# A change to a kernel

A Trainium2 kernel in Tile. Each change is traced through the code before it is run; then its result is given, and at the end why.

## The inputs

From the reference program:

~~~python
D_MODEL = 1024
BATCH = 1
SEQ = 1024
DEPTH = 1
GRID_W = 64
CTX_LEN = 256
D_BRANCH = D_MODEL // 2
NA_HEAD_DIM = 64
NA_HEADS = D_BRANCH // NA_HEAD_DIM
WIN_ROWS = 8
WIN_COLS = 16
Q_COLS = 16
BAND_COLS = min(Q_COLS + WIN_COLS, GRID_W)
SHORT_CONV_W = 3
CONF_CONV_W = 31
N_BRANCH = 3
EPS = 1e-6
NEG_INF = -1e30
A_Q = 0 * D_BRANCH
A_K = 1 * D_BRANCH
A_V = 2 * D_BRANCH
A_Z = 3 * D_BRANCH
B_B = 4 * D_BRANCH
B_C = 5 * D_BRANCH
B_V = 6 * D_BRANCH
B_Z = 7 * D_BRANCH
C_GLU = 8 * D_BRANCH
C_Z = 10 * D_BRANCH
GATES = 11 * D_BRANCH
D_IN = GATES + N_BRANCH * D_MODEL
kernel_name = 'hybrid_na_shortconv_conformer_dit'
_drawn_inputs = setup_inputs
def setup_inputs(seed: int = 0) -> dict:
    key = jax.random.key(seed)
    ks = jax.random.split(key, 20)
    def nrm(k, shape, scale):
        return jax.random.normal(k, shape, jnp.float32) * scale
    return {
        'x': nrm(ks[0], (BATCH, SEQ, D_MODEL), 1.0),
        'c': nrm(ks[1], (BATCH, D_MODEL), 1.0),
        'ctx': nrm(ks[2], (BATCH, CTX_LEN, D_MODEL), 1.0),
        'c_ctx': nrm(ks[3], (D_MODEL,), 1.0),
        'norm_g': 1.0 + nrm(ks[4], (DEPTH, D_MODEL), 0.05),
        'w_ada': nrm(ks[5], (DEPTH, D_MODEL, 3 * D_MODEL), D_MODEL ** -0.5),
        'b_ada': nrm(ks[6], (DEPTH, 3 * D_MODEL), 0.02),
        'w_in': nrm(ks[7], (DEPTH, D_MODEL, D_IN), D_MODEL ** -0.5),
        'q_norm_g': 1.0 + nrm(ks[8], (DEPTH, NA_HEAD_DIM), 0.05),
        'k_norm_g': 1.0 + nrm(ks[9], (DEPTH, NA_HEAD_DIM), 0.05),
        'rpb': nrm(ks[10], (DEPTH, NA_HEADS, 2 * WIN_ROWS - 1, 2 * WIN_COLS - 1), 0.1),
        'conv_short_w': nrm(ks[11], (DEPTH, SHORT_CONV_W, D_BRANCH), SHORT_CONV_W ** -0.5),
        'conv_conf_w': nrm(ks[12], (DEPTH, CONF_CONV_W, D_BRANCH), CONF_CONV_W ** -0.5),
        'conv_conf_b': nrm(ks[13], (DEPTH, D_BRANCH), 0.02),
        'ln_conf_g': 1.0 + nrm(ks[14], (DEPTH, D_BRANCH), 0.05),
        'ln_conf_b': nrm(ks[15], (DEPTH, D_BRANCH), 0.02),
        'w_out_a': nrm(ks[16], (DEPTH, D_BRANCH, D_MODEL), D_BRANCH ** -0.5),
        'w_out_b': nrm(ks[17], (DEPTH, D_BRANCH, D_MODEL), D_BRANCH ** -0.5),
        'w_out_c': nrm(ks[18], (DEPTH, D_BRANCH, D_MODEL), D_BRANCH ** -0.5),
        'w_o': nrm(ks[19], (DEPTH, D_MODEL, D_MODEL), D_MODEL ** -0.5),
    }
def setup_inputs(seed=0):
    import zlib
    import numpy as np
    out = dict(_drawn_inputs(seed))
    spreads = {}
    factors = {'ctx': 3.369,
     'q_norm_g': 8.0,
     'k_norm_g': 8.0,
     'rpb': 49.503,
     'conv_conf_b': 8.0,
     'ln_conf_g': 7.172,
     'ln_conf_b': 27.228}
    for name, (base, spread) in spreads.items():
        noise = np.random.default_rng([zlib.crc32(name.encode()), seed]).standard_normal(out[name].shape)
        drawn = base * np.exp(spread * noise) if base else spread * noise
        out[name] = __import__('jax').numpy.asarray(drawn.astype(out[name].dtype))
    for name, factor in factors.items():
        out[name] = (out[name] * factor).astype(out[name].dtype)
    return out
~~~

## The kernel

This version passes the check below.

~~~python
from contextlib import ExitStack
import concourse.bass as bass
import concourse.tile as tile
from concourse import mybir
from concourse._compat import with_exitstack
from concourse.masks import make_identity
F32 = mybir.dt.float32
F32R = mybir.dt.float32r
BF16 = mybir.dt.bfloat16
AF = mybir.ActivationFunctionType
ALU = mybir.AluOpType
AX = mybir.AxisListType
PSUM = bass.MemoryType.PSUM
DRAM = bass.MemoryType.DRAM
P = 128
D = 1024
KT = 8
S = 1024
L = 256
EPS = 1e-6
HD = 64
IMG_W = 48
TYPE_OFF = (0, 288, 672)
MASK_N = 960
MASK_PAD = 1024
WARM = 10
NT = 2
ROWS = 14
LAG = 3
EARLY = 6
RAW1 = 6
CTX_AT = (8, 3, 3, 3)
ZB_AHEAD = 3
LO_POOL, LO_POOL2, W_POOL = (7,), (4, 5, 6, 7), (0, 1, 2, 4, 5, 6)
CTX_ROWS = {0: 1, 1: 2, 2: 3, 3: 4, 4: 5, 5: 6, 6: 7, 7: 7}
@with_exitstack
def tile_hybrid(ctx: ExitStack, tc, x, xT, cx, cond, crow, ng, w_ada, b_ada, wqkv, wz,
                wout, wo, qg, kg, rpbs, mask, cs, cf, cfb, lng, lnb, out):
    nc = tc.nc
    pe, act, dve, pool = nc.tensor, nc.scalar, nc.vector, nc.gpsimd
    cst = ctx.enter_context(tc.tile_pool(name="cst", bufs=1))
    hp_pool = ctx.enter_context(tc.tile_pool(name="hT", bufs=1))
    wp = ctx.enter_context(tc.tile_pool(name="w", bufs=9))
    dram = ctx.enter_context(tc.tile_pool(name="dram", bufs=1, space=DRAM))
    mctx = ExitStack()
    ps_m = mctx.enter_context(tc.tile_pool(name="ps_m", bufs=2, space=PSUM))
    ps_q = mctx.enter_context(tc.tile_pool(name="ps_q", bufs=1, space=PSUM))
    cst.tile([P, 56], F32, name="pad0")
    ident = cst.tile([P, P], F32, name="ident")
    make_identity(nc, ident)
    ones = cst.tile([P, P], F32, name="ones")
    pool.memset(ones, 1.0)
    half_neg = cst.tile([P, 8], F32, name="half_neg")
    pool.memset(half_neg, -0.5)
    def const(src, shape, name):
        t = cst.tile(shape, F32, name=name)
        nc.sync.dma_start(t, src)
        return t
    def rsqrt_mean(dst, ss, n, k):
        pool.tensor_scalar(out=dst, in0=ss, scalar1=1.0 / n, scalar2=EPS, op0=ALU.mult, op1=ALU.add)
        pool.tensor_tensor(out=dst, in0=dst, in1=half_neg[:, :k], op=ALU.pow)
    def split_chunk(src, n, lo_eng, raw=None):
        if raw is None:
            raw = wp.tile([P, 384], F32, tag="wr", name="wr", bufs=3)
            nc.sync.dma_start(raw[:, :n], src)
        hi = wp.tile([P, 384], F32R, tag="wh", name="wh")
        act.copy(hi[:, :n], raw[:, :n])
        lo = wp.tile([P, 384], F32R, tag="wl", name="wl")
        state["lo"] = lo_eng.tensor_tensor(out=lo[:, :n], in0=raw[:, :n], in1=hi[:, :n].bitcast(F32), op=ALU.subtract)
        return hi, lo
    def load_w(src, kts, lo_eng):
        parts = []
        for k0 in range(0, kts, 3):
            n = min(3, kts - k0)
            hi, lo = split_chunk(src[:, k0 * P : (k0 + n) * P], n * P, lo_eng)
            for i in range(n):
                parts.append((hi[:, i * P : (i + 1) * P], lo[:, i * P : (i + 1) * P]))
        return parts
    def mm3(ps, terms):
        n = len(terms)
        for i, (ah, al, bh, bl) in enumerate(terms):
            pe.matmul(ps, ah, bh, start=i == 0, stop=False)
            pe.matmul(ps, ah, bl, start=False, stop=False)
            pe.matmul(ps, al, bh, start=False, stop=i == n - 1)
    def qkv_weights(hp):
        return [split_chunk(wqkv[hp, :, k * 384 : (k + 1) * 384], 384, (dve, pool)[k % 2]) for k in range(KT)]
    vd = [dram.tile([S, P], F32, name=f"vd{i}") for i in range(4)]
    yad = [dram.tile([P, S], F32, name=f"yad{i}") for i in range(4)]
    ud = [dram.tile([P, S], F32, name=f"ud{i}") for i in range(4)]
    zad = [dram.tile([P, S], F32, name=f"zad{i}") for i in range(4)]
    zbd = [dram.tile([P, S], F32, name=f"zbd{i}") for i in range(ZB_AHEAD)]
    ZA, BG, CG, BV, BZ, CA, CGL, CZ, GT = 0, 4, 8, 12, 16, 20, 24, 28, 32
    B512 = [slice(0, 512), slice(512, 1024)]
    state = {}
    qg8 = cst.tile([P, 1], F32, name="qg8")
    kgn = cst.tile([P, 1], F32, name="kgn")
    def qkv(hp, w=None, cts=None, first=(), psc=None, mid=None):
        w = w or qkv_weights(hp)
        qT = a1.tile([P, S], F32, tag="qT", name="qT")
        kT = a1.tile([P, 8, P], F32, tag="kT", name="kT")
        kcT = a1.tile([P, L], F32, tag="kcT", name="kcT")
        tms = []
        def image(ts):
            for t in ts:
                sl = slice(t * P, (t + 1) * P)
                if t < len(first):
                    ps = first[t]
                else:
                    ps = ps_m.tile([P, 512], F32, tag="m", name="ps")
                    mm3(ps[:, :384], [(hcols(0, k, sl), hcols(1, k, sl), w[k][0], w[k][1]) for k in range(KT)])
                tm = a1.tile([P, 256], F32, tag="tm", name="tm", bufs=5)
                raw = a1.tile([P, 384], F32, tag="raw", name="raw", bufs=3)
                act.copy(raw, ps[:, :384])
                norm(raw[:, :256], tm, 4)
                nc.scalar.dma_start(vd[hp][sl, :], raw[:, 256:])
                tms.append(tm)
                if t % 4 == 3:
                    hf = t // 4
                    ps = ps_q.tile([P, 512], F32, tag="q", name="psq")
                    v = ps.rearrange("p (b r c) -> p r b c", b=4, r=8, c=16)
                    for i in range(4):
                        pe.transpose(out=v[:, 2 * i : 2 * i + 2], in_=tms[i][:, :P], identity=ident)
                    act.activation(qT[:, hf * 512 : hf * 512 + 512], ps, AF.Identity, scale=qg8)
                    ps = ps_q.tile([P, 512], F32, tag="q", name="psk")
                    v = ps.rearrange("p (j r c) -> p r j c", j=8, r=8, c=8)
                    for i in range(4):
                        pe.transpose(out=v[:, 2 * i : 2 * i + 2], in_=tms[i][:, P:], identity=ident)
                    act.activation(kT[:, :, hf * HD : hf * HD + HD], ps.rearrange("p (j n) -> p j n", j=8), AF.Identity, scale=kgn)
                    tms.clear()
        def values():
            vb = a1.tile([P, 8, P], F32, tag="vb", name="vb")
            vsrc = vd[hp].rearrange("(r j c) d -> j r c d", r=16, j=8, c=8)
            for j in range(8):
                nc.sync.dma_start(vb[:, j, :], vsrc[j])
            return vb
        def context():
            vc = [a1.tile([P, 2, P], F32R, tag=f"vc{h}", name="vc") for h in range(2)]
            pc = psc or [ps_m.tile([P, 512], F32, tag="m", name="psc"), ps_q.tile([P, 512], F32, tag="q", name="psc")]
            for k in range(KT):
                if cts:
                    cht = cts[k // 2][:, k % 2]
                else:
                    cht = a1.tile([P, 2 * L], F32R, tag="cht", name="cht", bufs=4)
                    nc.sync.dma_start(cht.bitcast(F32), chd[k])
                wh, wl = w[k][0][:, 128:384], w[k][1][:, 128:384]
                for t in range(2):
                    o = pc[t][:, :256]
                    a, b = cht[:, t * P : t * P + P], cht[:, L + t * P : L + t * P + P]
                    pe.matmul(o, a, wh, start=k == 0, stop=False)
                    pe.matmul(o, a, wl, start=False, stop=False)
                    pe.matmul(o, b, wh, start=False, stop=k == KT - 1)
            pst_ = ps_q.tile([P, 512], F32, tag="q", name="pskc")
            for t in range(2):
                tm = a1.tile([P, 256], F32, tag="tm", name="tmc", bufs=5)
                raw = a1.tile([P, 384], F32, tag="raw", name="rawc", bufs=3)
                act.copy(raw[:, :256], pc[t][:, :256])
                norm(raw[:, :P], tm[:, :P], 2)
                pe.transpose(out=pst_[:, t * P : (t + 1) * P], in_=tm[:, :P], identity=ident)
                for h in range(2):
                    hs = slice(h * HD, h * HD + HD)
                    hi, lo = vc[h][:, t, hs], vc[h][:, t, HD - h * HD : P - h * HD]
                    src = raw[:, P + h * HD : P + h * HD + HD]
                    act.copy(hi, src)
                    pool.tensor_tensor(out=lo, in0=src, in1=hi.bitcast(F32), op=ALU.subtract)
            act.activation(kcT, pst_[:, :L], AF.Identity, scale=kgn)
            return vc
        if mid:
            image(range(8))
            mid()
            vc = context()
        else:
            image(range(CTX_AT[hp]))
            vc = context()
            image(range(CTX_AT[hp], 8))
        vb = values()
        state[hp] = (qT, kT, kcT, vb, vc)
    def norm(ps, dst, n):
        sq = a1.tile([P, 256], F32, tag="sqh", name="sqh", bufs=1)
        act.activation(sq[:, : n * HD], ps, AF.Square)
        ss = cst.tile([P, 4], F32, tag="ssh", name="ssh", bufs=3)
        dve.tensor_reduce(out=ss[:, :n], in_=sq[:, : n * HD].rearrange("p (h d) -> p h d", d=HD), axis=AX.X, op=ALU.add)
        rsqrt_mean(ss[:, :n], ss[:, :n], HD, n)
        dve.tensor_tensor(out=dst.rearrange("p (h d) -> p h d", d=HD), in0=ps.rearrange("p (h d) -> p h d", d=HD),
                          in1=ss[:, :n].rearrange("p (h o) -> p h o", o=1).broadcast_to([P, n, HD]), op=ALU.mult)
    hlf = [[hp_pool.tile([P, 2, 512], F32R, name=f"ha{k}") for k in range(KT)]]
    def hcols(part, k, sl):
        o = sl.start // 512
        return hlf[o][k][:, part, sl.start - o * 512 : sl.stop - o * 512]
    rp = ctx.enter_context(tc.tile_pool(name="rp", bufs=6, side="right"))
    chd = dram.tile([KT, P, 2 * L], F32, name="chd")
    def tmp(name="tmp"):
        return rp.tile([P, 512], F32, tag="tmp", name=name)
    a1ctx = ExitStack()
    a1 = a1ctx.enter_context(tc.tile_pool(name="a1", bufs=1))
    A_t = cst.tile([P, KT, 2], F32, name="A_t")
    B_t = cst.tile([P, KT, 2], F32, name="B_t")
    def glu(i, load=None):
        for _ in glu_steps(i, load):
            pass
    def glu_steps(i, load=None):
        sg = []
        load = load or (lambda src: load_w(src, KT, pool))
        w = load(wz[CGL + i])
        for b in range(2):
            ps = ps_m.tile([P, 512], F32, tag="m", name="gps")
            mm3(ps, [(w[k][0], w[k][1], hcols(0, k, B512[b]), hcols(1, k, B512[b])) for k in range(KT)])
            t = tmp("flt")
            act.activation(t, ps, AF.Sigmoid)
            sg.append(t)
        yield
        w = load(wz[CA + i])
        for b in range(2):
            ps = ps_m.tile([P, 512], F32, tag="m", name="aps")
            mm3(ps, [(w[k][0], w[k][1], hcols(0, k, B512[b]), hcols(1, k, B512[b])) for k in range(KT)])
            dve.tensor_tensor(out=sg[b], in0=ps, in1=sg[b], op=ALU.mult)
            nc.sync.dma_start(ud[i][:, B512[b]], sg[b])
    with tc.tile_pool(name="st", bufs=1) as st, tc.tile_pool(name="ps_t", bufs=1, space=PSUM) as pst:
        zr = rp.tile([P, 512], F32R, tag="tmp", name="zr")
        dve.tensor_copy(zr, half_neg[:, 0:1].broadcast_to([P, 512]))
        warm = pst.tile([P, 512], F32, tag="t", name="warm", bufs=NT)
        for i in range(WARM):
            pe.matmul(warm, zr[:, :P], zr, start=True, stop=True)
        def row4k(name, dt=F32):
            return st.tile([P, D], dt, tag="row", name=name, bufs=ROWS)
        def four(t):
            return t.rearrange("p (a b n) -> p a b n", a=2, b=2)
        def two(t):
            return t.rearrange("p (a n) -> p a n", a=2)
        cond_t = const(cond, [P, KT, 2], "cond_t")
        sig = cst.tile([P, KT, 2], F32, name="sig")
        act.activation(sig, cond_t, AF.Sigmoid)
        dve.tensor_tensor(out=cond_t, in0=cond_t, in1=sig, op=ALU.mult)
        def silu_rows(i):
            r = row4k("sc1") if i else st.tile([P, D], F32, name="sc")
            for h in range(2):
                ps = pst.tile([P, 512], F32, tag="t", name="c_ps", bufs=NT)
                for k in range(4):
                    pe.transpose(out=ps[:, k * P : k * P + P], in_=cond_t[:, 4 * h + k, i : i + 1].broadcast_to([P, P]), identity=ident)
                if i:
                    act.copy(r[:, B512[h]], ps)
                else:
                    dve.tensor_copy(r[:, B512[h]], ps)
            return four(r)
        def load_w_ada(k):
            ws = []
            for j in (1, 0):
                w = four(hp_pool.tile([P, D], F32, tag=f"hb{7 - 2 * k - j}", name="wada") if 2 * k + j < EARLY else row4k("wada"))
                nc.sync.dma_start(w, four(w_ada[j, k]))
                ws.append(w)
            return ws
        def load_x(src, t, x_):
            nc.sync.dma_start(x_, four(src[t * P : (t + 1) * P, :]))
            return x_
        def normed(xt, eng=dve):
            sq = st.tile([P, 2, 2, 256], BF16, tag="sq", name="sq")
            ss = st.tile([P, 1], F32, tag="ss", name="ss", bufs=2)
            act.activation(sq, xt, AF.Square, accum_out=ss)
            rs = st.tile([P, 1], F32, tag="rs", name="rs", bufs=2)
            rsqrt_mean(rs, ss, D, 1)
            eng.tensor_scalar(out=xt, in0=xt, scalar1=rs, scalar2=None, op0=ALU.mult)
            return xt
        def modulated(k, tiles, i, hi, lo, on=act, sub=dve):
            n = len(tiles) * P
            pt = pst.tile([P, 512], F32, tag="t", name="xT_ps", bufs=NT)
            for j, xt in enumerate(tiles):
                pe.transpose(out=pt[:, j * P : (j + 1) * P], in_=xt[:, k // 4, k % 4 // 2, k % 2 * P : k % 2 * P + P], identity=ident)
            a, b = A_t[:, k, i : i + 1], B_t[:, k, i : i + 1]
            act.activation(hi, pt[:, :n], AF.Identity, bias=b, scale=a)
            xh = st.tile([P, 512], F32, tag="xh", name="xh", bufs=3)
            if on is act:
                act.activation(xh[:, :n], pt[:, :n], AF.Identity, bias=b, scale=a)
            else:
                dve.tensor_scalar(out=xh[:, :n], in0=pt[:, :n], scalar1=a, scalar2=b, op0=ALU.mult, op1=ALU.add)
            sub.tensor_tensor(out=lo, in0=xh[:, :n], in1=hi.bitcast(F32), op=ALU.subtract)
        sc = silu_rows(0)
        ng_t = const(ng, [P, KT], "ng_t")
        b_t = const(b_ada, [P, 24], "b_t")
        b1 = cst.tile([P, KT], F32, name="b1")
        pool.tensor_scalar(out=b1, in0=b_t[:, 8:16], scalar1=1.0, scalar2=None, op0=ALU.add)
        x0 = [load_x(x, t, four(a1.tile([P, D], F32, tag=("qT", "kT", "vb")[t], name="xt")) if t < 3 else four(row4k("xt"))) for t in range(4)]
        wa = [load_w_ada(0)]
        scx = silu_rows(1)
        first = [ps_m.tile([P, 512], F32, tag="m", name="ps") for t in range(2)]
        first += [pst.tile([P, 512], F32, tag="k", name="ps", bufs=3) for t in range(3)]
        first.append(ps_q.tile([P, 512], F32, tag="q", name="ps"))
        dx = st.tile([P, KT, 2], F32, name="dx")
        w0 = []
        def image_ada(k):
            junk = st.tile([P, 2, 2, 256], BF16, tag="junk", name="junk", bufs=1)
            da = st.tile([P, 2], F32, tag="da", name="da", bufs=2)
            for j in range(2):
                dve.scalar_tensor_tensor(out=junk, in0=wa[k][j], scalar=1.0, in1=sc, op0=ALU.mult, op1=ALU.mult,
                                         accum_out=da[:, j : j + 1])
            dve.tensor_scalar(out=A_t[:, k, 0:1], in0=da[:, 0:1], scalar1=b1[:, k : k + 1], scalar2=ng_t[:, k : k + 1], op0=ALU.add, op1=ALU.mult)
            state["ada"] = dve.tensor_scalar(out=B_t[:, k, 0:1], in0=da[:, 1:2], scalar1=b_t[:, k : k + 1], scalar2=None, op0=ALU.add)
        def ctx_ada(i):
            k, j = i // 2, i % 2
            w, d = wa[k][j], dx[:, k, j : j + 1]
            if i not in CTX_ROWS:
                junk = st.tile([P, 2, 2, 256], BF16, tag="junk", name="junk", bufs=1)
                dve.scalar_tensor_tensor(out=junk, in0=w, scalar=1.0, in1=scx, op0=ALU.mult, op1=ALU.mult, accum_out=d)
            else:
                pool.tensor_tensor(out=w, in0=w, in1=scx, op=ALU.mult)
                sq = st.tile([P, 2, 2, 256], BF16, tag="sq", name="sq")
                act.activation(sq, w, AF.Identity, accum_out=d)
        image_ada(0)
        for xt in x0:
            normed(xt)
        x1, lo_ins = [], []
        def outer(k, ts):
            for t in ts:
                o, sl = first[t][:, :384], slice(t * P, t * P + P)
                pe.matmul(o, hcols(0, k, sl), w0[k][0], start=k == 0, stop=False)
                pe.matmul(o, hcols(0, k, sl), w0[k][1], start=False, stop=False)
                pe.matmul(o, hcols(1, k, sl), w0[k][0], start=False, stop=k == KT - 1)
        hlf.append([])
        def second(k):
            hlf[1].append(hp_pool.tile([P, 2, 512], F32R, tag=f"hb{k}", name=f"hb{k}"))
            modulated(k, x1, 0, hcols(0, k, slice(512, 768)), hcols(1, k, slice(512, 768)), act, (dve, pool)[k in LO_POOL2])
            outer(k, (4, 5))
        for k in range(KT):
            raw = tmp("wraw")[:, :384]
            nc.sync.dma_start(raw, wqkv[0, :, k * 384 : k * 384 + 384])
            w0.append(split_chunk(None, 384, (dve, pool)[k in W_POOL], raw))
            if k:
                wa.append(load_w_ada(k))
                image_ada(k)
            modulated(k, x0, 0, hcols(0, k, B512[0]), hcols(1, k, B512[0]), act, (dve, pool)[k in LO_POOL])
            outer(k, range(4))
            lo_ins.append(state["lo"].ins)
            with tc.issue_after(lo_ins[-1]):
                for i in range(2 * KT):
                    if CTX_ROWS.get(i) == k:
                        ctx_ada(i)
            if k == 1:
                x1 += [normed(load_x(x, t, four(row4k("xt")))) for t in (4, 5)]
            if k >= LAG:
                second(k - LAG)
        for k in range(KT - LAG, KT):
            second(k)
        with tc.issue_after(state["ada"].ins):
            for i in range(2 * KT):
                if i not in CTX_ROWS:
                    ctx_ada(i)
        qg_t = const(qg, [P, 1], "qg_t")
        kg_t = const(kg, [P, 1], "kg_t")
        dve.tensor_scalar(out=qg8, in0=qg_t, scalar1=HD ** -0.5, scalar2=None, op0=ALU.mult)
        dve.tensor_scalar(out=kgn, in0=kg_t, scalar1=-1.0, scalar2=None, op0=ALU.mult)
        def rest_image():
            x1 = [normed(load_x(x, t, four(row4k("xt")))) for t in (6, 7)]
            for k in range(KT):
                modulated(k, x1, 0, hcols(0, k, slice(768, S)), hcols(1, k, slice(768, S)), (act, dve)[k % 4 > 0])
        rest_image()
        xc = [normed(load_x(cx, t, four(row4k("xt"))), (dve, pool)[t]) for t in range(2)]
        pool.tensor_tensor(out=A_t[:, :, 1], in0=dx[:, :, 0], in1=b1, op=ALU.add)
        pool.tensor_tensor(out=A_t[:, :, 1], in0=A_t[:, :, 1], in1=ng_t, op=ALU.mult)
        pool.tensor_tensor(out=B_t[:, :, 1], in0=dx[:, :, 1], in1=b_t[:, :8], op=ALU.add)
        ch0 = []
        def load_rows(src):
            hi, lo = row4k("ghi", F32R), row4k("glo", F32R)
            for o in range(0, D, 384):
                sl = slice(o, min(o + 384, D))
                raw = wp.tile([P, 384], F32, tag="wr", name="wr", bufs=3)
                n = sl.stop - o
                nc.sync.dma_start(raw[:, :n], src[:, sl])
                act.copy(hi[:, sl], raw[:, :n])
                dve.tensor_tensor(out=lo[:, sl], in0=raw[:, :n], in1=hi[:, sl].bitcast(F32), op=ALU.subtract)
            return [(hi[:, k * P : k * P + P], lo[:, k * P : k * P + P]) for k in range(KT)]
        def context_h():
            for k in range(0, KT, 2):
                c = two(row4k("ch0", F32R))
                for i in range(2):
                    modulated(k + i, xc, 1, c[:, i, :L], c[:, i, L:], dve, pool)
                nc.sync.dma_start(chd[k : k + 2].rearrange("k p n -> p k n"), c.bitcast(F32))
                ch0.append(c)
        def middle():
            g = glu_steps(0, load_rows)
            for c in (0, 1, 0):
                context_h() if c else next(g, None)
        w1raw = []
        for k in range(0, RAW1, 2):
            r = row4k("w1raw")
            nc.sync.dma_start(r[:, :768], wqkv[1, :, k * 384 : k * 384 + 768])
            w1raw += [r[:, :384], r[:, 384:768]]
        qkv(0, w0, ch0, first, [pst.tile([P, 512], F32, tag="k", name="psc", bufs=3) for _ in range(2)], middle)
        w1 = [split_chunk(wqkv[1, :, k * 384 : k * 384 + 384], 384, (dve, pool)[k % 2], w1raw[k] if k < RAW1 else None)
              for k in range(KT)]
    with tc.tile_pool(name="at", bufs=1, reuse_waits="tile") as at, \
            tc.tile_pool(name="ps_s", bufs=1, space=PSUM) as ps_s, \
            tc.tile_pool(name="ps_p", bufs=2, space=PSUM) as ps_p:
        mk = []
        mka = at.tile([P, 2, MASK_PAD], BF16, name="mka")
        for hf in range(2):
            m = mka[:, hf]
            for i in range(3):
                o, n = TYPE_OFF[i], (288, 384, 288)[i]
                mt_ = tmp("mt_")
                nc.sync.dma_start(mt_[:, :n], mask[hf, :, o : o + n])
                act.copy(m[:, o : o + n], mt_[:, :n])
            mk.append(m)
        qlz = []
        for h in range(2):
            t = at.tile([P, S], F32R, name=f"qlz{h}")
            pool.memset(t[HD - h * HD : P - h * HD].bitcast(F32), 0.0)
            qlz.append(t)
        pbuf = []
        for i in range(4):
            t = at.tile([P, 768], F32, name=f"pbuf{i}")
            pad = t[:, :512].rearrange("p (j m) -> p j m", j=4)
            pool.memset(pad[:, :, 96:] if i % 2 == 0 else pad[:, :, :32], 0.0)
            pbuf.append(t)
        def stacks(hp, h):
            qT, kT, kcT, vb, vc = state[hp]
            hs = slice(h * HD, h * HD + HD)
            os = slice(HD - h * HD, P - h * HD)
            qd = at.tile([P, S], F32R, tag=f"qd{h}", name="qd")
            ql = qlz[h]
            ks = at.tile([P, 8, P], F32R, tag=f"ks{h}", name="ks")
            kc = at.tile([P, L], F32R, tag=f"kc{h}", name="kc")
            vs = at.tile([P, 8, P], F32R, tag=f"vs{h}", name="vs")
            dve.tensor_copy(qd[hs], qT[hs])
            dve.tensor_copy(qd[os], qT[hs])
            dve.tensor_tensor(out=ql[hs], in0=qT[hs], in1=qd[hs].bitcast(F32), op=ALU.subtract)
            act.copy(kc[hs], kcT[hs])
            dve.tensor_tensor(out=kc[os], in0=kcT[hs], in1=kc[hs].bitcast(F32), op=ALU.subtract)
            act.copy(ks[hs], kT[hs])
            dve.tensor_tensor(out=ks[os], in0=kT[hs], in1=ks[hs].bitcast(F32), op=ALU.subtract)
            act.copy(vs[:, :, hs], vb[:, :, hs])
            pool.tensor_tensor(out=vs[:, :, os], in0=vb[:, :, hs], in1=vs[:, :, hs].bitcast(F32), op=ALU.subtract)
            return qd, ql, ks, kc, vs, vc[h]
        def attend(hp):
            ya = at.tile([P, 16, 64], F32, tag="ya", name="ya", bufs=1)
            for h in range(2):
                head = 2 * hp + h
                qd, ql, ks, kc, vs, vc = stacks(hp, h)
                hs = slice(h * HD, h * HD + HD)
                os = slice(HD - h * HD, P - h * HD)
                vt = []
                for hf in range(2):
                    v = at.tile([P, 12, IMG_W], F32, tag="vimg", name="vimg", bufs=2)
                    nc.sync.dma_start(v, rpbs[head, :, 4 - 4 * hf : 16 - 4 * hf])
                    vt.append(v)
                for cb in range(4):
                    j0, j1 = max(0, 2 * cb - 1), min(8, 2 * cb + 3)
                    n = j1 - j0
                    ty = (0, 1, 1, 2)[cb]
                    jj = j0 - (2 * cb - 1)
                    pts = []
                    for hf in range(2):
                        bias = at.tile([P, 384], F32, tag="bias", name="bias", bufs=3)
                        bv = bias[:, : n * 96].rearrange("p (j r c) -> p j r c", j=n, r=12)
                        iv = vt[hf][:, :, jj * 8 : (jj + n) * 8].rearrange("p r (j c) -> p j r c", j=n)
                        mv = mk[hf][:, TYPE_OFF[ty] : TYPE_OFF[ty] + n * 96].rearrange("p (j r c) -> p j r c", j=n, r=12)
                        pool.tensor_tensor(out=bv, in0=mv, in1=iv, op=ALU.subtract)
                        sl = ps_s.tile([P, 512], F32, tag="sl", name="sl")
                        sc = ps_s.tile([P, 512], F32, tag="sc", name="sc")
                        qs = slice(hf * 512 + cb * P, hf * 512 + cb * P + P)
                        rs = slice(hf * 32, hf * 32 + 96)
                        slv = sl[:, : n * 96].rearrange("p (j m) -> p j m", j=n)
                        pe.matmul(sc[:, :L], qd[:, qs], kc, start=True, stop=False)
                        pe.matmul(sc[:, :L], ql[:, qs], kc, start=False, stop=True)
                        pe.matmul(slv, qd[:, qs], ks[:, j0:j1, rs], start=True, stop=False)
                        pe.matmul(slv, ql[:, qs], ks[:, j0:j1, rs], start=False, stop=True)
                        mn = cst.tile([P, 4], F32, tag="mn", name="mn", bufs=4)
                        dve.tensor_reduce(out=mn[:, 0:1], in_=sc[:, :L], axis=AX.X, op=ALU.min)
                        pt = pbuf[(cb % 2) * 2 + hf]
                        pl = pt[:, :512].rearrange("p (j m) -> p j m", j=4)[:, :n, rs]
                        dve.tensor_tensor_reduce(pl, slv, bias[:, : n * 96].rearrange("p (j m) -> p j m", j=n),
                                                 1.0, mn[:, 0:1], ALU.add, ALU.min, mn[:, 1:2])
                        act.activation(pt[:, 512:768], sc[:, :L], AF.Exp, bias=mn[:, 1:2], scale=-1.0, accum_out=mn[:, 2:3])
                        act.activation(pl, pl, AF.Exp, bias=mn[:, 1:2], scale=-1.0, accum_out=mn[:, 3:4])
                        dve.tensor_tensor(out=mn[:, 0:1], in0=mn[:, 2:3], in1=mn[:, 3:4], op=ALU.add)
                        dve.reciprocal(out=mn[:, 0:1], in_=mn[:, 0:1])
                        dve.tensor_scalar(out=pl, in0=pl, scalar1=mn[:, 0:1], scalar2=None, op0=ALU.mult)
                        dve.tensor_scalar(out=pt[:, 512:768], in0=pt[:, 512:768], scalar1=mn[:, 0:1], scalar2=None, op0=ALU.mult)
                        pts.append(pt)
                    chunks = [(c * P, vs[:, j0 + c, :]) for c in range(n)] + [(512 + t * P, vc[:, t, :]) for t in range(2)]
                    py = ps_s.tile([P, 512], F32, tag="py", name="py")
                    for g in range(0, n + 2, 2):
                        m = min(2, n + 2 - g)
                        pp = ps_p.tile([P, 512], F32, tag="pp", name="pp")
                        for c in range(m):
                            o = chunks[g + c][0]
                            for hf in range(2):
                                pe.transpose(out=pp[:, c * 256 + hf * P : c * 256 + hf * P + P],
                                             in_=pts[hf][:, o : o + P], identity=ident)
                        ph = at.tile([P, 512], F32R, tag="ph", name="ph", bufs=3)
                        act.copy(ph[:, : m * 256], pp[:, : m * 256])
                        plo = at.tile([P, 512], F32R, tag="plo", name="plo", bufs=3)
                        dve.tensor_tensor(out=plo[:, : m * 256], in0=pp[:, : m * 256], in1=ph[:, : m * 256].bitcast(F32), op=ALU.subtract)
                        for c in range(m):
                            a = chunks[g + c][1]
                            cs_ = slice(c * 256, c * 256 + 256)
                            pe.matmul(py[:, :256], a, ph[:, cs_], start=g + c == 0, stop=False)
                            pe.matmul(py[:, :256], a, plo[:, cs_], start=False, stop=g + c == n + 1)
                    yl = at.tile([P, 256], F32, tag="yl", name="yl", bufs=2)
                    act.copy(yl[hs], py[os, :256])
                    dve.tensor_tensor(out=ya[hs, :, cb * 16 : cb * 16 + 16],
                                      in0=py[hs, :256].rearrange("p (r c) -> p r c", c=16),
                                      in1=yl[hs].rearrange("p (r c) -> p r c", c=16), op=ALU.add)
            nc.sync.dma_start(yad[hp], ya.rearrange("p r c -> p (r c)"))
        def silu_out(ct, dst):
            w = load_w(wz[ct], KT, pool)
            for b in range(2):
                ps = ps_m.tile([P, 512], F32, tag="m", name="zaps")
                mm3(ps, [(w[k][0], w[k][1], hcols(0, k, B512[b]), hcols(1, k, B512[b])) for k in range(KT)])
                t = tmp("flt")
                act.activation(t, ps, AF.Sigmoid)
                dve.tensor_tensor(out=t, in0=ps, in1=t, op=ALU.mult)
                nc.sync.dma_start(dst[:, B512[b]], t)
        for hp in range(4):
            attend(hp)
            if hp < 3:
                qkv(hp + 1, w1 if hp == 0 else None)
            if hp < 3:
                glu(hp + 1)
        for i in range(4):
            silu_out(ZA + i, zad[i])
        for i in range(ZB_AHEAD):
            silu_out(BZ + i, zbd[i])
        ahead = {}
        for dm in range(2):
            w = load_w(wz[GT + KT + dm], KT, pool)
            ahead[1, dm] = []
            for b in range(2):
                ps = ps_m.tile([P, 512], F32, tag="m", name="gps")
                mm3(ps, [(w[k][0], w[k][1], hcols(0, k, B512[b]), hcols(1, k, B512[b])) for k in range(KT)])
                t = tmp("gsig")
                act.activation(t, ps, AF.Sigmoid)
                ahead[1, dm].append(t)
    mctx.close()
    a1ctx.close()
    bp = ctx.enter_context(tc.tile_pool(name="bp", bufs=1, reuse_waits="tile"))
    ps_x = ctx.enter_context(tc.tile_pool(name="ps_x", bufs=6, space=PSUM, reuse_waits="tile"))
    ps_l = ctx.enter_context(tc.tile_pool(name="ps_l", bufs=2, space=PSUM, reuse_waits="tile"))
    cnt = [0]
    def zproj(ct):
        w = load_w(wz[ct], KT, pool if ct % 2 else dve)
        banks = []
        for b in range(2):
            ps = ps_x.tile([P, 512], F32, tag="x", name="zps")
            sl = slice(b * 512, b * 512 + 512)
            mm3(ps, [(w[k][0], w[k][1], hcols(0, k, sl), hcols(1, k, sl)) for k in range(KT)])
            banks.append(ps)
        return banks
    def silu(ps):
        t = tmp("sg")
        act.activation(t, ps, AF.Sigmoid)
        dve.tensor_tensor(out=t, in0=ps, in1=t, op=ALU.mult)
        return t
    def split(hi, lo, src, eng):
        act.copy(hi, src)
        eng.tensor_tensor(out=lo, in0=src, in1=hi.bitcast(F32), op=ALU.subtract)
    def big(name, n=S, dt=F32):
        return bp.tile([P, n], dt, tag="big", name=name, bufs=24)
    def ytile(name):
        return big(name, dt=F32R)
    cf_t = const(cf, [P, 4, 31], "cf_t")
    cfb_t = const(cfb, [P, 4], "cfb_t")
    lng_t = const(lng, [P, 4], "lng_t")
    lnb_t = const(lnb, [P, 4], "lnb_t")
    cs_t = const(cs, [P, 4, 3], "cs_t")
    cst.tile([P, 16], F32, name="pad1")
    onesr = cst.tile([P, P], F32R, name="onesr")
    cst.tile([P, 112], F32, name="pad2")
    act.copy(onesr, ones)
    cv = []
    def conv_steps():
        for i in range(4):
            u = big("upad", 1056)
            pool.memset(u[:, 0:15], 0.0)
            pool.memset(u[:, 1039:1056], 0.0)
            nc.sync.dma_start(u[:, 15:1039], ud[i])
            y = big(f"cv{i}")
            cv.append(y)
            dve.tensor_scalar(out=y, in0=u[:, 0:S], scalar1=cf_t[:, i, 0:1], scalar2=cfb_t[:, i : i + 1], op0=ALU.mult, op1=ALU.add)
            yield
            for j in range(1, 31):
                dve.scalar_tensor_tensor(out=y, in0=u[:, j : j + S], scalar=cf_t[:, i, j : j + 1], in1=y, op0=ALU.mult, op1=ALU.add)
                yield
    conv = conv_steps()
    def conv_step(n):
        for _ in range(n):
            next(conv, None)
    gate = cst.tile([P, KT], F32, name="gate")
    cr = big("cr")
    nc.sync.dma_start(cr, crow[0:1, :].broadcast_to([P, D]))
    crs = big("crs")
    act.activation(crs, cr, AF.Sigmoid)
    pool.tensor_tensor(out=crs, in0=crs, in1=cr, op=ALU.mult)
    for k in range(KT):
        gw = big("gw")
        nc.sync.dma_start(gw, w_ada[2, k])
        dve.tensor_tensor_reduce(gw, gw, crs, 1.0, 0.0, ALU.mult, ALU.add, gate[:, k : k + 1])
    dve.tensor_tensor(out=gate, in0=gate, in1=b_t[:, 16:24], op=ALU.add)
    mt = [None] * KT
    mfin = []
    def merge(br, ys):
        for dm in range(KT):
            gs = ahead.get((br, dm))
            if gs is None:
                g = zproj(GT + br * KT + dm)
            w = load_w(wout[br, dm], 4, dve if dm % 2 else pool)
            if br == 1:
                mt[dm] = big("mt")
                conv_step(8)
            if gs is None:
                gs = []
                for b in range(2):
                    t = tmp("gsig")
                    act.activation(t, g[b], AF.Sigmoid)
                    gs.append(t)
            for b in range(2):
                sl = B512[b]
                ps = ps_x.tile([P, 512], F32, tag="x", name="ops")
                mm3(ps, [(w[k][0], w[k][1], ys[k][0][:, sl], ys[k][1][:, sl]) for k in range(4)])
                if br == 1:
                    dve.tensor_tensor(out=mt[dm][:, sl], in0=ps, in1=gs[b], op=ALU.mult)
                else:
                    dve.tensor_tensor(out=gs[b], in0=ps, in1=gs[b], op=ALU.mult)
                    (pool if br == 0 else dve).tensor_tensor(out=mt[dm][:, sl], in0=mt[dm][:, sl], in1=gs[b], op=ALU.add)
            if br == 2:
                mh = big("mh", dt=F32R)
                ml = big("ml", dt=F32R)
                for b in range(2):
                    split(mh[:, B512[b]], ml[:, B512[b]], mt[dm][:, B512[b]], dve)
                mfin.append((mh, ml))
    yb_s = []
    for i in range(4):
        u = big("bu", 1026)
        pool.memset(u[:, 0:1], 0.0)
        pool.memset(u[:, 1025:1026], 0.0)
        conv_step(4)
        c = zproj(CG + i)
        cc = []
        for b in range(2):
            t = tmp("cg")
            act.copy(t, c[b])
            cc.append(t)
        conv_step(4)
        v = zproj(BV + i)
        for b in range(2):
            dve.tensor_tensor(out=u[:, 1 + b * 512 : 513 + b * 512], in0=v[b], in1=cc[b], op=ALU.mult)
        y = big("by")
        dve.tensor_scalar(out=y, in0=u[:, 0:S], scalar1=cs_t[:, i, 0:1], scalar2=None, op0=ALU.mult)
        for j in (1, 2):
            dve.scalar_tensor_tensor(out=y, in0=u[:, j : j + S], scalar=cs_t[:, i, j : j + 1], in1=y, op0=ALU.mult, op1=ALU.add)
        conv_step(4)
        g = zproj(BG + i)
        for b in range(2):
            dve.tensor_tensor(out=y[:, B512[b]], in0=g[b], in1=y[:, B512[b]], op=ALU.mult)
        conv_step(4)
        if i >= ZB_AHEAD:
            z = zproj(BZ + i)
        yh, yl_ = ytile("ybh"), ytile("ybl")
        for b in range(2):
            if i < ZB_AHEAD:
                t = tmp("zb")
                nc.sync.dma_start(t, zbd[i][:, B512[b]])
            else:
                t = silu(z[b])
            pool.tensor_tensor(out=t, in0=t, in1=y[:, B512[b]], op=ALU.mult)
            split(yh[:, B512[b]], yl_[:, B512[b]], t, dve)
        yb_s.append((yh, yl_))
    merge(1, yb_s)
    conv_step(200)
    def ltmp(name):
        return bp.tile([P, 512], F32, tag="ltmp", name=name, bufs=2)
    def col_sums(src_fn):
        res = []
        for b in range(2):
            ps = ps_l.tile([P, 512], F32, tag="l", name="sums")
            for i in range(4):
                s = src_fn(i, b)
                hi = bp.tile([P, 512], F32R, tag="lnh", name="lnh", bufs=2)
                lo = bp.tile([P, 512], F32R, tag="lnl", name="lnl", bufs=2)
                split(hi, lo, s, dve)
                pe.matmul(ps, onesr, hi, start=i == 0, stop=False)
                pe.matmul(ps, onesr, lo, start=False, stop=i == 3)
            res.append(ps)
        return res
    sums = col_sums(lambda i, b: cv[i][:, B512[b]])
    for b in range(2):
        for i in range(4):
            dve.scalar_tensor_tensor(out=cv[i][:, B512[b]], in0=sums[b], scalar=-1.0 / 512, in1=cv[i][:, B512[b]], op0=ALU.mult, op1=ALU.add)
    def square(i, b):
        t = ltmp("sq")
        act.activation(t, cv[i][:, B512[b]], AF.Square)
        return t
    sums = col_sums(square)
    var = cst.tile([P, KT], F32, name="var")
    for b in range(2):
        for t in range(4):
            j = ltmp("junk")
            dve.tensor_tensor_reduce(j[:, :P], sums[b][:, t * P : (t + 1) * P], ident, 1.0, 0.0, ALU.mult, ALU.add,
                                     var[:, b * 4 + t : b * 4 + t + 1])
    rsqrt_mean(var, var, 512, KT)
    for b in range(2):
        ps = ps_l.tile([P, 512], F32, tag="l", name="rstd")
        for t in range(4):
            j = ltmp("diag")
            dve.tensor_scalar(out=j[:, :P], in0=ident, scalar1=var[:, b * 4 + t : b * 4 + t + 1], scalar2=None, op0=ALU.mult)
            pe.matmul(ps[:, t * P : (t + 1) * P], ones, j[:, :P], start=True, stop=True)
        for i in range(4):
            c = cv[i][:, B512[b]]
            dve.tensor_tensor(out=c, in0=ps, in1=c, op=ALU.mult)
            dve.tensor_scalar(out=c, in0=c, scalar1=lng_t[:, i : i + 1], scalar2=lnb_t[:, i : i + 1], op0=ALU.mult, op1=ALU.add)
            t = ltmp("lsg")
            act.activation(t, c, AF.Sigmoid)
            pool.tensor_tensor(out=c, in0=c, in1=t, op=ALU.mult)
    ya_s = []
    for i in range(4):
        ya, za_ = big("yain"), big("zain")
        nc.sync.dma_start(ya, yad[i])
        nc.sync.dma_start(za_, zad[i])
        yh, yl_ = ytile("yah"), ytile("yal")
        for b in range(2):
            pool.tensor_tensor(out=ya[:, B512[b]], in0=za_[:, B512[b]], in1=ya[:, B512[b]], op=ALU.mult)
            split(yh[:, B512[b]], yl_[:, B512[b]], ya[:, B512[b]], dve)
        ya_s.append((yh, yl_))
    merge(0, ya_s)
    ys = []
    for i in range(4):
        z = zproj(CZ + i)
        yh, yl_ = ytile("ych"), ytile("ycl")
        for b in range(2):
            t = silu(z[b])
            pool.tensor_tensor(out=t, in0=t, in1=cv[i][:, B512[b]], op=ALU.mult)
            split(yh[:, B512[b]], yl_[:, B512[b]], t, dve)
        ys.append((yh, yl_))
    merge(2, ys)
    for dm in range(KT):
        w = load_w(wo[dm], KT, pool if dm % 2 else dve)
        xr = big("xr")
        nc.sync.dma_start(xr, xT[dm])
        for b in range(2):
            ps = ps_x.tile([P, 512], F32, tag="x", name="fin")
            sl = B512[b]
            mm3(ps, [(w[k][0], w[k][1], mfin[k][0][:, sl], mfin[k][1][:, sl]) for k in range(KT)])
            o = tmp("o")
            dve.scalar_tensor_tensor(out=o, in0=ps, scalar=gate[:, dm : dm + 1], in1=xr[:, sl], op0=ALU.mult, op1=ALU.add)
            nc.sync.dma_start(out[dm, :, sl], o)
def _mask():
    import numpy as np
    m = np.zeros((2, P, MASK_N), np.float32)
    for hf in range(2):
        for ty, cb in enumerate((0, 1, 3)):
            j0, j1 = max(0, 2 * cb - 1), min(8, 2 * cb + 3)
            r = np.arange(8)[:, None] + 8 * hf
            kr = np.arange(12)[None, :] + 4 * hf
            rs = np.clip(r - 4, 0, 8)
            okr = (kr >= rs) & (kr < rs + 8)
            c = np.arange(16)[:, None] + 16 * cb
            kc = np.arange(j0 * 8, j1 * 8)[None, :]
            st = np.clip(c - 8, 0, 48)
            okc = ((kc >= st) & (kc < st + 16)).reshape(16, j1 - j0, 8)
            ok = okr[:, None, None, :, None] & okc[None, :, :, None, :]
            n = (j1 - j0) * 96
            m[hf, :, TYPE_OFF[ty] : TYPE_OFF[ty] + n] = np.where(ok, 0.0, 1e30).reshape(P, n)
    return m
def arrays(i):
    import numpy as np
    a = {n: np.asarray(v) for n, v in i.items()}
    c = np.ascontiguousarray
    w_in, w_ada = a["w_in"][0], a["w_ada"][0]
    x = a["x"][0]
    rp = np.pad(a["rpb"][0], ((0, 0), (4, 5), (8, 9)))
    sh, sr, sc = rp.strides
    rp = np.lib.stride_tricks.as_strided(rp[:, 7:, 15:], (8, 8, 16, 16, IMG_W), (sh, -sr, -sc, sr, sc))
    return {
        "x": c(x),
        "xT": c(x.T).reshape(KT, P, S),
        "cx": c(a["ctx"][0]),
        "cond": c(np.stack([a["c"][0], a["c_ctx"]], -1).reshape(KT, P, 2).transpose(1, 0, 2)),
        "crow": c(a["c"].reshape(1, D)),
        "ng": c(a["norm_g"][0].reshape(KT, P).T),
        "w_ada": c(w_ada.T).reshape(3, KT, P, D),
        "b_ada": c(a["b_ada"][0].reshape(24, P).T),
        "wqkv": c(w_in[:, :1536].reshape(KT, P, 3, 4, P).transpose(3, 1, 0, 2, 4)).reshape(4, P, KT * 384),
        "wz": c(w_in[:, 1536:].reshape(KT, P, 56, P).transpose(2, 1, 0, 3)).reshape(56, P, D),
        "wout": c(np.stack([a[n][0] for n in ("w_out_a", "w_out_b", "w_out_c")])
                  .reshape(3, 4, P, KT, P).transpose(0, 3, 2, 1, 4)).reshape(3, KT, P, 512),
        "wo": c(a["w_o"][0].reshape(KT, P, KT, P).transpose(2, 1, 0, 3)).reshape(KT, P, D),
        "qg": c(np.tile(a["q_norm_g"][0], 2).reshape(P, 1)),
        "kg": c(np.tile(a["k_norm_g"][0], 2).reshape(P, 1)),
        "rpbs": c(rp).reshape(8, P, 16, IMG_W),
        "mask": _mask(),
        "cs": c(a["conv_short_w"][0].reshape(3, 4, P).transpose(2, 1, 0)),
        "cf": c(a["conv_conf_w"][0].reshape(31, 4, P).transpose(2, 1, 0)),
        "cfb": c(a["conv_conf_b"][0].reshape(4, P).T),
        "lng": c(a["ln_conf_g"][0].reshape(4, P).T),
        "lnb": c(a["ln_conf_b"][0].reshape(4, P).T),
    }
def build(ins):
    import concourse.bacc as bacc
    nc = bacc.Bacc("TRN2", target_bir_lowering=False, num_devices=1, dynamic_dma_scratch_size=1024)
    aps = {n: nc.dram_tensor(f"in_{n}", v.shape, F32, kind="ExternalInput").ap() for n, v in ins.items()}
    out = nc.dram_tensor("out_0", (KT, P, S), F32, kind="ExternalOutput").ap()
    with tile.TileContext(nc, schedule_with_timeline_sim=True) as tc:
        tile_hybrid(tc, **aps, out=out)
    return nc
def kernel(**inputs):
    from concourse.bass_utils import run_bass_kernel_spmd
    import numpy as np
    ins = arrays(inputs)
    nc = build(ins)
    r = run_bass_kernel_spmd(nc, [{f"in_{n}": v for n, v in ins.items()}], core_ids=[0])
    return np.ascontiguousarray(r.results[0]["out_0"].reshape(D, S).T).reshape(1, S, D)
~~~

## The check

Each version is built for the chip and then run in the instruction-level simulator with its race detector on. The run must end, and the outputs must be finite and agree with the reference within bounds. A version can fail by a data race, a semaphore race, a deadlock, NaN or inf, wrong values, a read of memory that it has not written, or a refusal by the build. The simulator fills memory that was never written with NaN and refuses most reads of bytes that still belong to an earlier tile. Tile gives a tile its slot at its first write; tiles of one tag take their slots in the order in which the code first writes them, while other ready work may be reordered; a deadlock over slots is found when the kernel is built.

## Change 1, to the kernel above

~~~diff
--- before.py
+++ after.py
@@ -552,7 +552,7 @@
         act.copy(hi, src)
         eng.tensor_tensor(out=lo, in0=src, in1=hi.bitcast(F32), op=ALU.subtract)
     def big(name, n=S, dt=F32):
-        return bp.tile([P, n], dt, tag="big", name=name, bufs=24)
+        return bp.tile([P, n], dt, tag="big", name=name, bufs=22)
     def ytile(name):
         return big(name, dt=F32R)
     cf_t = const(cf, [P, 4, 31], "cf_t")
@@ -567,7 +567,7 @@
     cv = []
     def conv_steps():
         for i in range(4):
-            u = big("upad", 1056)
+            u = bp.tile([P, 1152], F32, tag="u", name="upad", bufs=2)
             pool.memset(u[:, 0:15], 0.0)
             pool.memset(u[:, 1039:1056], 0.0)
             nc.sync.dma_start(u[:, 15:1039], ud[i])
@@ -627,7 +627,7 @@
                 mfin.append((mh, ml))
     yb_s = []
     for i in range(4):
-        u = big("bu", 1026)
+        u = bp.tile([P, 1152], F32, tag="u", name="bu", bufs=2)
         pool.memset(u[:, 0:1], 0.0)
         pool.memset(u[:, 1025:1026], 0.0)
         conv_step(4)
~~~

### Trace

1. Hunks.
 - `big`: tag "big" in pool `bp` goes from 24 slots to 22.
 - `upad`: leaves "big" for a new tag "u", 1152 fp32 wide, 2 slots.
 - `bu`: moves to the same tag "u". No index, PSUM bank or hand-written semaphore changes.

2. Space. Before, the widest "big" tile was 1056 fp32 = 4224 B, so 24 slots took 101376 B. Now "big" is at most 1024 fp32: 22 × 4096 = 90112 B, plus 2 × 4608 = 9216 B for "u", giving 99328 B. That is 2048 B less in the same pool, so no new pressure arises.

3. Bytes of `u`. `upad` writes 0:15, 15:1039 and 1039:1056. The last tap j=30 reads 30:1054, inside the written part. `bu` writes 0, 1:513, 513:1025 and 1025. Tap 2 reads 2:1026. Columns up to 1151 are never read, so no NaN enters.

4. Can tag "u" jam on two slots? `conv_steps` yields 31 times per channel, and each i of the `bu` loop takes 4×4 = 16 steps.
 - i=0: bu0 takes one slot, upad0 the other at step 1.
 - i=1: bu1 needs bu0 gone; its last read is tap j=2 of i=0, earlier in the code. Step 32 opens upad1, after the taps of bu1 and the last tap of upad0 (step 31).
 - i=2: bu2 is beside upad1. i=3: bu3 replaces bu2. Step 63 opens upad2 after upad1's last tap (step 62) and bu3's taps.
 - merge(1): step 94, in dm=3, opens upad3 after upad2's last tap.
 At most two are live at once, and each release lies earlier in the code. Only the overlap shrinks.

5. Is "big" enough up to merge(0)? The gate part holds `cr`, `crs` and passing `gw` tiles, few at a time. After the `bu` loop: cv0..cv2 and 8 yb tiles, 11. By the end of merge(1): 4 cv + 8 mt + 8 yb = 20. In the `ya_s` loop at i=3: 4 cv + 8 mt + 6 earlier yah/yal + yain, zain, yah, yal = 22, exactly full. The earlier yain/zain have finished their splits. It fits.

6. merge(2). Before it: 8 mt + 8 ych/ycl. At dm, before mt[dm] dies, the count is (8−dm) + 8 + 2(dm+1) = 18 + dm. dm=0 gives 18, dm=4 gives 22, dm=5 gives 23, dm=6 gives 24. At dm=7 the ys tiles have had their last `mm3` before mh, so 1 + 16 = 17. Code order thus wants 24, the old number; with 22, ml5 finds no slot when its turn comes. Held are mt5..mt7, 8 ys, 10 mfin and mh5 = 22.

7. Is that a cycle? ml5 needs one release. mt5 waits on ml5 itself, mt6 and mt7 on later splits, mfin on the final loop. The ys tiles wait only on the matmuls of dm=6 and dm=7. Those need `zproj`, `load_w`, "x" banks, tmp tiles and `ys`; none needs ml5 or mh6. At dm=6 the gs tiles are freed by the add into mt6, and banks by the sigmoid and the multiply, all without a new "big" tile. dm=7 runs the same way. Its last `mm3` frees 8 slots, then ml5, mh6, ml6, mh7 and ml7 follow in tag order. First writes within a tag are held in order, but this other work is ready and may go ahead of the blocked subtract.

8. Does the scheduler really pass a blocked first write? The printed code answers. In the first phase wada (k=2, j=1) sits in tag `hb2`, one slot. `second(2)` at k=5 first writes the new hb2, yet `CTX_ROWS` has 5: 6, so `ctx_ada(5)`, the old tile's last reader, comes at k=6, later in the code. The base builds, so later work did overtake a first write blocked on a slot. There, one of two "t" banks stays held; in merge(2) the blocked ml5 holds no bank or tmp.

9. Final loop: mfin 16 + `xr` from 22 slots leaves 6 for xr. Data ordering across the moved tiles comes from Tile's tracked releases. The `ud[i]` DMA and its write in `glu_steps` are untouched, and the memsets on Pool and the DMA fill disjoint columns of a tracked tile.

10. Weighing. The riskiest point is the first write of ml5 at dm=5, one slot short in code order. It closes through the ys reads in `mm3(ps, [... ys[k][0] ...])` of dm=6 and 7, which need nothing from ml5. What remains is a build deadlock if the scheduler will not run that far ahead. Values do not change. The forecast is a pass, with deadlock as the alternative.

Verdict before the run: it passes the check (chance of passing: 75 in 100).

### Result

The version passed the check.

## Why change 1 passed

A near version deadlocked:

~~~text
DeadlockException: Deadlock detected!
Tile yal_8556 (needed by I-8559, InstTensorTensor from kernel.py::553) is waiting for a slot of tag 'big' of pool 'bp' (bufs=20); all of that tag's slots are held by cv0_6415, cv1_6898, cv2_7396, cv3_7790, mt_7493, mt_7542, mt_7659, mt_7780, mt_7906, mt_8027, mt_8148, mt_8269, yah_8519, yah_8531, yah_8543, yah_8555, yain_8551, yal_8520, yal_8532, yal_8544.
Tile zps_8923 (needed by I-8924, InstMatmult from kernel.py::82) is waiting for a slot of tag 'x' of pool 'ps_x' (bufs=6); all of that tag's slots are held by ops_8647, ops_8662, ops_8761, ops_8776, ops_8875, ops_8890.
[cut]
~~~

From that version to this one:

~~~diff
--- before.py
+++ after.py
@@ -553,5 +553,5 @@
         eng.tensor_tensor(out=lo, in0=src, in1=hi.bitcast(F32), op=ALU.subtract)
     def big(name, n=S, dt=F32):
-        return bp.tile([P, n], dt, tag="big", name=name, bufs=20)
+        return bp.tile([P, n], dt, tag="big", name=name, bufs=22)
     def ytile(name):
         return big(name, dt=F32R)
@@ -568,5 +568,5 @@
     def conv_steps():
         for i in range(4):
-            u = bp.tile([P, 1152], F32, tag="u", name="upad", bufs=4)
+            u = bp.tile([P, 1152], F32, tag="u", name="upad", bufs=2)
             pool.memset(u[:, 0:15], 0.0)
             pool.memset(u[:, 1039:1056], 0.0)
@@ -628,5 +628,5 @@
     yb_s = []
     for i in range(4):
-        u = bp.tile([P, 1152], F32, tag="u", name="bu", bufs=4)
+        u = bp.tile([P, 1152], F32, tag="u", name="bu", bufs=2)
         pool.memset(u[:, 0:1], 0.0)
         pool.memset(u[:, 1025:1026], 0.0)
~~~

The tight place is the `ya_s` loop at i=3, under `big(..., bufs=22)`. None of these tiles can be freed early:
- the four cv wait for the later `CZ` loop;
- the eight mt wait for `merge(2)`, which reads them last;
- the yah/yal tiles wait for `mm3` in `merge(0)`, whose k loop over four needs the last pair too.

That makes 4 + 8 + 8 = 20 with the last yal. yain must also live, because the subtract that first writes yal reads it. The hard need is therefore 21; code order, with zain, gives 22.

The near run had 20. Its message lists 4 cv, 8 mt, 4 yah, 3 yal and yain_8551, with yal_8556 waiting. The stuck `zps_8923` is likely a consequence: six ops banks of `merge(0)` wait for the missing pair. Of the lines that differ, 20 against 22 explains this; the "u" count of 4 or 2 plays no part in the message.

`merge(2)` wants up to 24 in code order, but ml5 can wait: the matmuls of dm=6 and dm=7 need no new "big" tile and free eight ys slots.

Two "u" slots suffice, since each release precedes the third first write in the code. The deciding rule, from the message and the slot rule given with the check: a first write blocks while every slot of its tag is held, and this deadlocks only if each release depends on that write.

On a chip. No chip run of this version is shown, and a pass in the simulator leaves that open.

The trace in hindsight. The forecast was right. Steps 5 to 7 decided it. Step 8 is false. The recount agrees: 99328 B against 101376 B, openings at conv steps 32, 63 and 94, 22 at i=3 of the `ya_s` loop, and 18 + dm in `merge(2)`. Step 5 counts in code order; the near message omits zain, so it was already released and the hard need is 21. Step 5 gave the tightest place only a line, although it is where 20 slots fail. Step 8 pairs the wrong tiles: `load_w_ada` appends in the order `for j in (1, 0)`, so the tile in `hb2` is `wa[2][0]`, and its last reader is `ctx_ada(4)`. That call comes at k=5, before `second(2)` in the code, while `ctx_ada(5)` reads the tile in `hb3`. The `hb2` pairing is therefore no evidence that later work overtakes a blocked first write, and the remark about a held "t" bank falls with it. The pass settles the doubt left in step 10, whether the schedule gets past ml5.

To carry over. When a shared tag's slot count is cut, count at each peak only the tiles whose last reader depends on the blocked first write. A code-order total above the slot count is fatal only if no release can come before that write.
